# A change to a kernel

A Trainium2 kernel in raw Bass. Each change is traced through the code before it is run; then its result is given, and at the end why.

## The inputs

From the reference program:

~~~python
D_MODEL = 1024
BATCH = 1
SEQ = 256
DEPTH = 1
POOL_WIDTH = D_MODEL // 2
POOL_WINDOWS = (2, 4, 8, 16)
POOL_GROUPS = len(POOL_WINDOWS)
POOL_GC = POOL_WIDTH // POOL_GROUPS
HEAD_DIM = 64
ATTN_HEADS = (D_MODEL // 2) // HEAD_DIM
ATTN_WIDTH = ATTN_HEADS * HEAD_DIM
MOBA_BLOCK = 256
MOBA_TOPK = 3
QUERY_CHUNK = 64
ROPE_THETA = 500000.0
ROT_DIM = HEAD_DIM // 4
N_BRANCH = 2
IN_WIDTH = 2 * POOL_WIDTH + 4 * ATTN_WIDTH + N_BRANCH * D_MODEL
EPS = 1e-6
D_MIX = D_MODEL
RET_HEADS = 4
RET_DK = 128
RET_DV = 128
RET_CHUNK = 128
NSA_HEADS = 8
NSA_KV_GROUPS = 2
NSA_HPG = NSA_HEADS // NSA_KV_GROUPS
NSA_DH = 64
CMP_LEN = 32
CMP_STRIDE = 16
CMP_HID = 256
SEL_BLOCK = 64
SEL_TOPN = 16
WINDOW = 512
Q_BLOCK = 128
FORCED_SCORE = 1e9
ROPE_THETA_2 = 10000.0
PEER_HEADS = 8
PEER_NKEYS = 128
PEER_EXPERTS = PEER_NKEYS * PEER_NKEYS
PEER_TOPK = 16
PEER_DQ = 256
PEER_DHALF = PEER_DQ // 2
PEER_TOK_BLOCK = 128
NORM_EPS = 1e-6
KV_COLS = NSA_KV_GROUPS * NSA_DH
def setup_inputs(seed=0):
    out = dict(first_inputs(seed))
    for name, value in second_inputs(seed + 1).items():
        if name != "x":
            out[name + "_2"] = value
    return out
def setup_inputs(seed=0):
    import zlib
    import numpy as np
    out = dict(_drawn_inputs(seed))
    spreads = {}
    factors = {'b_ada': 8.0,
     'g_norm': 5.375,
     'pool_scale': 4.367,
     'b_ada_2': 3.038,
     'g_norm_mix_2': 7.641,
     'pe_cmp_k_2': 8.0,
     'pe_cmp_v_2': 7.079,
     'w_cmp_k1_2': 3.254,
     'b_cmp_k1_2': 8.0,
     'w_cmp_k2_2': 3.15,
     'b_cmp_v1_2': 40.959,
     'g_norm_ffn_2': 6.717,
     'g_norm_final_2': 7.839}
    for name, (base, spread) in spreads.items():
        noise = np.random.default_rng([zlib.crc32(name.encode()), seed]).standard_normal(out[name].shape)
        drawn = base * np.exp(spread * noise) if base else spread * noise
        out[name] = __import__('jax').numpy.asarray(drawn.astype(out[name].dtype))
    for name, factor in factors.items():
        out[name] = (out[name] * factor).astype(out[name].dtype)
    return out
~~~

## The kernel

This version passes the check below. Parts that the changes do not touch are left out, as marked.

~~~python
from contextlib import ExitStack
import numpy as np
import concourse.bass as bass
from concourse import mybir
F32 = mybir.dt.float32
F32R = mybir.dt.float32r
U32 = mybir.dt.uint32
ALU = mybir.AluOpType
ACT = mybir.ActivationFunctionType
AX = mybir.AxisListType.X
P = 128
T = 256
NT = T // P
D = 1024
C = D // P
# ... lines 16 to 18 left out
H = 8
NEG = -1e30
LOWEST = -3e38
NCMP = 15
K16 = 16
RAW = 4
SPLIT = 2
BATCH = 4
# ... lines 27 to 35 left out
STREAM = []
# ... lines 37 to 49 left out
AT = {(name, i): n for n, (name, i, _, _) in enumerate(STREAM)}
ADA = [n for n, s in enumerate(STREAM) if s[3] == "dve"]
ROWS = [n for n, s in enumerate(STREAM) if s[3] == "row"]
# ... lines 53 to 58 stand in the diff
def ada_after(order, done):
    out = []
    while done[0] < len(ADA) and ADA[done[0]] < order:
        out.append(ADA[done[0]])
        done[0] += 1
    return out
def steps():
# ... lines 66 to 73 stand in the diff
            high(*SPLIT_PANELS[SPLIT_PANELS.index((name, i)) + 1])
# ... lines 75 to 81 left out
    def heads(first, count, later):
        for i in range(count + 2):
# ... lines 84 to 93 left out
            if 1 <= i <= count:
                out.append(("pT", first + i - 1))
# ... lines 96 to 102 stand in the diff
    ada_after(AT[("in1", 2)], ada)
    high("in1", 2, (0,))
# ... lines 105 to 107 left out
    panel("in1", 3)
# ... lines 109 to 156 stand in the diff
    out.extend(("peerq", k) for k in range(8))
    out.extend(("peers", k) for k in range(8))
    return out
# ... lines 160 to 175 stand in the diff
        LAST_USE[AT[s[1], s[2]]] = s
    elif s[0] == "up":
# ... lines 178 to 182 left out
    elif s[0] == "peerq":
        LAST_USE[AT["wq", s[1] // 2]] = s
    elif s[0] == "peers":
# ... lines 186 to 199 stand in the diff
        UNIT_END[k] = part_count
BUFFER_BEFORE = [max([m for m in range(k) if HIGH_AT[m] == HIGH_AT[k]], default=None) for k in range(len(UNITS))]
def tables():
    f = np.float32
    tok = np.arange(T, dtype=f)
# ... lines 205 to 243 left out
def program(nc, d, out):
    offsets = d["offsets"]
    with ExitStack() as ctx:
# ... lines 247 to 250 left out
        sem = lambda name: ctx.enter_context(nc.semaphore(name))
        G = sb("G", P * T)
        ring = sb("ring", (RAW + 2 * SPLIT) * D)
        x = sb("x", NT * D)
        hT3 = sb("hT3", C * T)
# ... lines 256 to 261 left out
        TMP = SLOTS * PANEL
        HALF = PANEL // 2
# ... lines 264 to 267 left out
        places = {place: over(f"{place[0]}_{place[1]}_r", place[0], place[1] + (TMP if place[0] == "G" else 0), HALF)
                  for place in dict.fromkeys(HIGH_AT + SPLIT_ROWS)}
# ... lines 270 to 273 left out
        def view(tensor, off, *dims):
            n = int(np.prod(dims))
            v = tensor[:, off:off + n]
            if len(dims) == 1:
                return v
            names = "abcd"[:len(dims)]
            sizes = {names[k]: dims[k] for k in range(1, len(dims))}
            return v.rearrange(f"p ({' '.join(names)}) -> p {' '.join(names)}", **sizes)
# ... lines 282 to 285 left out
        tmp = lambda off, *dims: view(G, TMP + off, *dims)
        rtm = lambda off, *dims: view(ring, off, *dims)
# ... lines 288 to 293 left out
        cmpadd, cmpok = table("cmpadd", NT, NCMP), table("cmpok", NT, NCMP)
# ... lines 295 to 301 stand in the diff
        v_nat = tmp(4096, NT, 512)
        qkT = tmp(5120, 2, 4, T)
        za, eza = tmp(7168, NT, 512), tmp(8192, NT, 512)
        u_nat = tmp(9216, NT, 512)
# ... lines 306 to 319 stand in the diff
        kv_twice = view(hT3, 0, 4, NT, 2 * P)
        kvT = tmp(12800, 4, 2, T)
        egate = tmp(14848, NT, 24)
        blk = tmp(14912, 2, 16, 2 * NCMP)
        hidT = tmp(15872, 2, 2, 2 * NCMP)
# ... lines 325 to 331 stand in the diff
        rpt = [rtm(6912 + 384 * k, 384) for k in range(2)]
# ... lines 333 to 348 left out
        dummy = col(8)
# ... lines 350 to 357 stand in the diff
        v16, i16u = tmp(8192, NT, 16, K16), tmp(8704, NT, 16, K16)
        cand = tmp(9728, H, K16, K16)
# ... lines 360 to 368 left out
        w_low = [view(x, 512 * k, BATCH, P) for k in range(2)]
# ... lines 370 to 381 left out
        ps = [ctx.enter_context(nc.psum_tensor(f"bank{b}", [P, 512], F32)) for b in (0, 1, 6, 7)]
        ps = ps[0:2] + [pair[1 + b // 2][:, (b % 2) * 512:(b % 2) * 512 + 512] for b in range(4)] + ps[2:4]
# ... lines 384 to 404 left out
        x_ready = sem("x_ready")
        blk_ready, cmp_ready, cmpe, cmpp = sem("blk_ready"), sem("cmp_ready"), sem("cmpe"), sem("cmpp")
        ret_p, ret_done, gn_var, gn_rstd = sem("ret_p"), sem("ret_done"), sem("gn_var"), sem("gn_rstd")
# ... lines 408 to 410 left out
        raw_in = [sem(f"raw_in{k}") for k in range(RAW)]
# ... lines 412 to 418 stand in the diff
        x_saved, x_reloaded = sem("x_saved"), sem("x_reloaded")
# ... lines 420 to 426 left out
        def bank_to_fill(eng, s):
            b, _, before, _ = USE[s]
            if before:
                eng.wait_ge(freed[b], before)
            return ps[b]
        def bank_full(ins, s):
            ins.then_inc(full[USE[s][0]], 1)
        def bank_read(eng, s):
            b, n, _, _ = USE[s]
            eng.wait_ge(full[b], n)
            return ps[b]
        def bank_free(ins, s):
            ins.then_inc(freed[USE[s][0]], 1)
        def evacuated(eng, s):
            eng.wait_ge(freed[USE[s][0]], USE[s][3])
        def wait_panel(eng, n, halves=(0, 1)):
            for half in halves:
                eng.wait_ge(panel_in[n % SLOTS][half], 16 * (n // SLOTS + 1))
            return slot[n % SLOTS]
# ... lines 446 to 467 left out
        def unit_views(k):
            n, half = UNITS[k]
            at = (n % SLOTS) * PANEL
            if STREAM[n][0] in ("poolup", "attnup"):
                cols = slice(half * 512, (half + 1) * 512)
                raw_half, low = (view(v, at, 4, D)[:, :, cols] for v in (G, wq_low_r))
                words = HALF
            else:
                words = STREAM[n][2] // 2
                raw_half, low = (view(v, at + half * words, 4, words // 4) for v in (G, wq_low_r))
            high = view(places[HIGH_AT[k]], 0, 4, words // 4)
            return raw_half, high, low
        def unit_done(eng, k):
            if isinstance(UNIT_END[k], int):
                eng.wait_ge(split_part, UNIT_END[k])
            else:
# ... lines 484 to 493 stand in the diff
            at = (n % SLOTS) * PANEL + (h % 2) * HALF
            high = view(wq_high_r, ((h + 1) % 3) * HALF, HALF)
# ... lines 496 to 504 left out
        def _(sp):
# ... lines 506 to 508 left out
            for n, (name, i, cols, user) in enumerate(STREAM):
# ... lines 510 to 512 left out
                for half in range(2):
                    part = slice(half * (cols // 2), (half + 1) * (cols // 2))
                    sp.dma_start(slot[n % SLOTS][:, part], src[:, part]).then_inc(panel_in[n % SLOTS][half], 16)
# ... lines 516 to 558 left out
        def _(pool):
            pool.memset(half_neg, -0.5).then_inc(half_set, 1)
            pool.wait_ge(half_set, 1)
            pool.wait_ge(squares, 1)
# ... lines 563 to 577 stand in the diff
                for t in range(NT):
                    evacuated(pool, ("proj", "in2" if which < 4 else "in2b", 5 if which < 4 else None, t))
# ... lines 580 to 587 stand in the diff
            for j in range(P):
                pool.wait_ge(high_ready, j + 1)
                pool.tensor_tensor(wsplit[:, j % SPLIT, 1, :], raw[:, j % RAW, :], wsplit[:, j % SPLIT, 0, :].bitcast(F32),
                                   ALU.subtract).then_inc(low_ready, 1)
# ... lines 592 to 595 left out
        def _(act):
# ... lines 597 to 601 left out
            for t in range(NT):
                nc.scalar.activation(xn[0][:, t, :], xv[:, t, :], ACT.Copy, scale=rstd[:, t:t + 1]).then_inc(xn_ready, 1)
            act.wait_ge(row_full, 1)
            nc.scalar.activation(row, ps[6][0:1, :], ACT.Copy).then_inc(row_copied, 1)
# ... lines 606 to 614 left out
            def x0_high_part(t, half):
# ... lines 616 to 621 stand in the diff
                nc.scalar.activation(h_high[:, c, tok], hT[2][:, c, tok], ACT.Copy).then_inc(h_high_ready, 1)
# ... lines 623 to 628 stand in the diff
                nc.scalar.activation(high, raw_half, ACT.Copy).then_inc(split_high, 1)
            def query_high(h):
                n, raw_half, high, _ = wq_half(h)
# ... lines 632 to 634 left out
                elif h >= 3:
                    b, count, _, _ = USE[("peerq", h - 3)]
                    act.wait_ge(full[b], count)
                nc.scalar.activation(high, raw_half, ACT.Copy).then_inc(wq_high, 1)
            for s in STEPS:
                kind = s[0]
                if kind == "xT" and s[2] == 1:
                    src = bank_read(act, s)
                    blk_n, t, half = s[1:]
                    if half == 0:
                        act.wait_ge(mod_ready, blk_n + 1)
                    for c in range(4):
                        cc = 4 * half + c
                        ins = nc.scalar.activation(hT[blk_n][:, cc, t * P:(t + 1) * P], src[:, c * P:(c + 1) * P],
                                                   ACT.Identity, scale=modA[:, blk_n, cc:cc + 1],
                                                   bias=modB[:, blk_n, cc:cc + 1])
                    bank_free(ins, s)
# ... lines 652 to 659 stand in the diff
                    unit_high(s[1])
                elif kind == "proj":
                    _, name, i, t = s
                    if name == "in1" and i in (2, 3):
                        pass
                    elif name == "in1" and i in (4, 0):
                        src = bank_read(act, s)
                        dst = v_nat if i == 4 else u_nat
# ... lines 668 to 712 left out
                elif kind == "poolT":
                    src = bank_read(act, s)
                    bank_free(nc.scalar.activation(dT[:, 2 * s[1]:2 * s[1] + 2, :],
# ... lines 716 to 728 stand in the diff
                elif kind == "hid":
# ... lines 730 to 761 left out
                elif kind == "peers":
                    src = bank_read(act, s)
                    t, part = divmod(s[1], 4)
                    bank_free(nc.scalar.activation(s_all[:, t, 4 * part:4 * part + 4, :],
                                                   src[:, :].rearrange("p (g n) -> p g n", g=4), ACT.Copy), s)
                if kind == "wout":
                    _, b, half, t = s
                    k, c = 4 * b + 2 * half + t, slice(half * 512, (half + 1) * 512)
                    act.wait_ge(x_added, k + 1)
# ... lines 771 to 779 stand in the diff
                    act.dma_start(w2v, d["w2v"]).then_inc(w2_in, 16)
            def high(n):
                act.wait_ge(raw_in[n % RAW], 16 * (n // RAW + 1))
                nc.scalar.activation(wsplit[:, n % SPLIT, 0, :], raw[:, n % RAW, :], ACT.Copy).then_inc(high_ready, 1)
# ... lines 784 to 792 left out
            def copy_low(m):
# ... lines 794 to 796 left out
                nc.scalar.activation(w_low[m % 2], wpair[m % 2][:, :, 1, :], ACT.Copy).then_inc(w_low_copied, 1)
            def keep_weights(m):
# ... lines 799 to 801 left out
                nc.scalar.activation(Gv[:, lo:P, m * BATCH:(m + 1) * BATCH], src[:, lo:P, :], ACT.Copy).then_inc(w_copied, 1)
# ... lines 803 to 836 left out
        def _(pe_):
# ... lines 838 to 843 left out
            def project(s, lhs, rhs, cols):
                bank = bank_to_fill(pe_, s)
                n = len(lhs)
                for c in range(n):
                    ins = mm(bank[:, 0:cols], lhs[c], rhs[c], start=(c == 0), stop=(c == n - 1))
                bank_full(ins, s)
# ... lines 850 to 875 left out
            make_row()
# ... lines 877 to 903 stand in the diff
                    continue
                if kind == "ada":
# ... lines 906 to 910 left out
                    gate = (name == "ada1" and i >= 4) or (name == "ada2" and i in (4, 5))
# ... lines 912 to 922 left out
                elif kind == "proj" and s[1] == "in1":
                    _, name, i, t = s
                    if t == 0:
                        outs = [(bank_to_fill(pe_, (*s[:3], tt)), slice(tt * P, (tt + 1) * P), (*s[:3], tt)) for tt in range(NT)]
# ... lines 927 to 944 stand in the diff
                    transposes(s, [qk_nat[:, qk, t, c * P:(c + 1) * P] for c in range(4)])
                elif kind == "rT":
                    _, qk, t = s
# ... lines 948 to 1036 left out
                elif kind == "upT":
                    t = s[1]
                    pe_.wait_ge(y_pool_ready, t + 1)
# ... lines 1040 to 1050 stand in the diff
                        pe_.wait_ge(merged_ready, t + 1)
# ... lines 1052 to 1075 stand in the diff
                    w = wait_panel(pe_, AT[("cmpk" if kv == 0 else "cmpv", None)]).rearrange("p (c n) -> p c n", c=16)
                    bank = bank_to_fill(pe_, s)
# ... lines 1078 to 1129 left out
                elif kind == "retO":
                    h = s[1]
                    pe_.wait_ge(ret_p, h + 1)
# ... lines 1133 to 1138 stand in the diff
                    mm(ps[5][:, c], r[:, P:T], v_nat[:, 0, c], start=True, stop=False, skip_group_check=True)
                    mm(ps[5][:, c], r[:, T:3 * P], v_nat[:, 1, c], start=False, stop=True, skip_group_check=True)\
                        .then_inc(ret_done, 1)
# ... lines 1142 to 1146 left out
                elif kind == "cmpO":
# ... lines 1148 to 1150 left out
                    mm(ps[6 + t][:, :], pcT[:, t, :], vbd.rearrange("p h e -> p (h e)"), start=False, stop=False,
                       skip_group_check=True)
# ... lines 1153 to 1265 left out
        def _(dve):
# ... lines 1267 to 1272 left out
            def block_variance(b, t):
# ... lines 1274 to 1279 left out
                else:
                    link(ts(ss[:, t:t + 1], sqx[:, t, 0:1], sqx[:, t, 1:2], 1.0 / D, ALU.add, ALU.mult))
                    ts(ss[:, t:t + 1], ss[:, t:t + 1], EPS, None, ALU.add).then_inc(var_ready, 1)
            def normed(b, t):
# ... lines 1284 to 1290 stand in the diff
                    dve.sem_inc(mod_ready, 1)
# ... lines 1292 to 1368 left out
            def head_norm(hh):
                k = hh % 2
                dve.wait_ge(sexp, hh + 1)
                link(nc.vector.reciprocal(rs[:, k, :], sm[:, k, :]))
                b = pbuf[k]
                h = hh % 8
                gi = None if hh < 8 else 3 * h + (1 if hh < 16 else 2)
                for lo, hi, t in ((0, P, 0), (P, 3 * P, 1)):
                    if gi is None:
                        ins = ts(b[:, lo:hi], b[:, lo:hi], rs[:, k, t:t + 1], None, ALU.mult)
                    else:
                        ins = ts(b[:, lo:hi], b[:, lo:hi], rs[:, k, t:t + 1], egate[:, t, gi:gi + 1], ALU.mult, ALU.mult)
                ins.then_inc(snorm, 1)
# ... lines 1382 to 1412 left out
            for s in STEPS:
# ... lines 1414 to 1501 left out
                elif kind == "cmpS":
# ... lines 1503 to 1512 left out
                    else:
                        ins.then_inc(cmp_ready, 1)
                        dve.wait_ge(cmpe, 2)
                        for tq in range(NT):
# ... lines 1517 to 1521 left out
                            link(tt(cs, cs, g0, ALU.mult))
# ... lines 1523 to 1530 stand in the diff
                elif kind == "ret":
                    h = s[1]
                    src = bank_read(dve, s)
                    if h >= 2:
                        dve.wait_ge(ret_done, h - 1)
# ... lines 1536 to 1568 left out
                elif kind == "wout":
# ... lines 1570 to 1578 left out
                    if b == 0:
                        tt(xg[:, t, c], xv[:, t, c], gfin[:, c], ALU.mult).then_inc(xg_ready, 1)
                    elif half == 0:
                        query_low(t)
                elif kind == "var":
# ... lines 1584 to 1589 stand in the diff
                        nc.vector.tensor_copy(merged[1][:, t, 512:D], ps[6 + t][:, :]).then_inc(merged_ready, 1)
                    dve.wait_ge(merged_ready, 2 * NT)
                    dve.sem_inc(o_freed, 2)
                elif kind == "gn":
                    dve.wait_ge(ret_done, 4)
# ... lines 1595 to 1602 left out
                    ts(cs.rearrange("p (t h) -> p t h", t=NT), bnv[:, :, :, 1], EPS, None, ALU.add).then_inc(gn_var, 1)
# ... lines 1604 to 1804 left out
~~~

## The check

Each version is built for the chip and then run in the instruction-level simulator with its race detector on. The run must end, and the outputs must be finite and agree with the reference within bounds. A version can fail by a data race, a semaphore race, a deadlock, NaN or inf, wrong values, a read of memory that it has not written, or a refusal by the build. The simulator fills memory that was never written with NaN and refuses most reads of bytes that still belong to an earlier tile. The race detector takes semaphore waits and drains, with what follows from them, as order. Queue order serves between TensorE's matmuls and transposes, except in the row-tile case below; on another engine it does not order a compute instruction's write after an earlier compute instruction's read, whatever the distance. It also counts as data races, when nothing orders them, two engines on one PSUM bank and 32-partition quadrant, reads included; two matmuls from different row tiles of one tiling mode into one bank and quadrant; and two Pool instructions in which different Q7 cores both read or both write the same 16 partitions, the cores being counted from each operand's start partition. A wait on an engine's compute instruction covers its earlier compute instructions. Most reads of SBUF or PSUM bytes last written under another tensor's name are refused, padding included.

## Change 1, to the kernel above

~~~diff
--- before.py
+++ after.py
@@ -53,6 +53,9 @@
 START = 3
 BLOCK_ONE = sum(n < AT["out1", 0] for n in ADA)
 SPLIT_PANELS = [("in1", i) for i in (2, 3, 4, 5, 0, 1, 6, 7, 8, 9)]
+SPLIT_PANELS += [("poolup", None), ("attnup", None), ("out1", 0), ("out1", 1), ("in2", 5), ("in2b", None), ("in2", 4)]
+SPLIT_PANELS += [("in2", i) for i in range(4)] + [("out2", 0), ("out2", 1)]
+BY_ROWS = [("out1", 0), ("out1", 1), ("in2", 5), ("in2b", None), ("in2", 4), ("out2", 0), ("out2", 1)]
 UNITS = [(AT[p], half) for p in SPLIT_PANELS for half in range(2)]
 UNIT = {u: k for k, u in enumerate(UNITS)}
 IN1_LATER = [("in1", 5), ("in1", 0), ("in1", 1), ("in1", 6), ("in1", 7), ("in1", 8), ("in1", 9)]
@@ -66,8 +69,6 @@
     out, ada = [], [0]
     def high(name, i, halves=(0, 1)):
         out.extend(("high", UNIT[AT[name, i], half]) for half in halves)
-    def low(name, i, halves=(0, 1)):
-        out.extend(("low", UNIT[AT[name, i], half]) for half in halves)
     def panel(name, i):
         sums = ada_after(AT[(name, i)], ada)
         if name == "in1" and i != 9:
@@ -96,7 +97,10 @@
             if i >= 2:
                 out.append(("pv", first + i - 2))
     def turn_over(b, between):
-        out.extend([("wout", b, 0, 0), ("wout", b, 0, 1), ("wout", b, 1, 0), ("var", b, 0), ("norm", b, 0), ("wout", b, 1, 1),
+        out.extend([("wout", b, 0, 0), ("wout", b, 0, 1)])
+        if b == 0:
+            out.append(("high", 29))
+        out.extend([("wout", b, 1, 0), ("var", b, 0), ("norm", b, 0), ("wout", b, 1, 1),
                     ("xT", b + 1, 0, 0), ("var", b, 1), ("xT", b + 1, 0, 1), ("norm", b, 1)])
         out.extend(between)
         out.extend(("xT", b + 1, 1, half) for half in range(2))
@@ -109,48 +113,52 @@
     panel("in1", 4)
     out.extend(("qkT", qk, t) for qk in range(2) for t in range(NT))
     later = [[("panel", *p)] for p in IN1_LATER]
-    later[6] = [("poolT", 0), ("poolT", 1)] + later[6]
-    later += [[("pool", 0), ("pool", 1)], [("upT", 0), ("upT", 1), ("up", "poolup", 0, 0), ("up", "poolup", 0, 1)]]
+    later[6] = [("poolT", 0), ("poolT", 1), ("high", 20)] + later[6]
+    later += [[("pool", 0), ("pool", 1), ("high", 21)],
+              [("upT", 0), ("upT", 1), ("high", 22), ("up", "poolup", 0, 0), ("up", "poolup", 1, 0)]]
     heads(0, H, later)
     out.append(("y",))
     for n in ada_after(AT[("poolup", None)], ada):
         out.append(("ada", n))
-    out.extend(("up", "poolup", 1, half) for half in range(2))
+    out.append(("high", 23))
+    out.extend(("up", "poolup", t, 1) for t in range(NT))
     out.extend(("oT", t) for t in range(NT))
-    out.extend(("up", "attnup", t, half) for t in range(NT) for half in range(2))
+    out.extend([("high", 24), ("high", 25)])
+    out.extend(("up", "attnup", t, half) for half in range(2) for t in range(NT))
     for n in ada_after(AT[("out1", 0)], ada):
         out.append(("ada", n))
     out.extend(("mT", 0, t, half) for t in range(NT) for half in range(2))
-    turn_over(0, [("proj", "in2", 5, 0)])
-    for item in [("proj", "in2", 5, 1)] + [("ada", n) for n in ada_after(AT[("in2", 5)], ada)]:
-        out.append(item)
+    out.extend([("high", 26), ("high", 27), ("high", 28)])
+    turn_over(0, [("xlow", 0), ("proj_head", "in2", 5, 0)])
+    out.extend([("xlow", 1), ("xout",)])
+    out.extend(("high", k) for k in range(30, 34))
+    out.extend(("proj", "in2", 5, t) for t in range(NT))
     panel("in2b", None)
     panel("in2", 4)
-    out.append(("kvT", 2))
-    out.extend(("nqT", t) for t in range(NT))
+    out.extend([("high", 34), ("high", 35), ("kvT", 2), ("kvT", 0), ("kvT", 1), ("unit", 34), ("nqT", 0), ("nqT", 1), ("kvT", 3),
+                ("high", 36)])
     n = ADA[-1]
     heads(8, 2 * H, [
-        [("half", "in2", 0, 0)],
-        [("kvT", 0), ("kvT", 1)],
-        [("blk", 0), ("half", "in2", 0, 1), ("blk", 1)],
+        [("unit", 35), ("half", "in2", 0, 0), ("half", "in2", 0, 1), ("blk", 0), ("blk", 1), ("high", 37)],
         [("hid", 0)],
-        [("half", "in2", 1, 0)],
+        [("unit", 36), ("high", 38)],
+        [("unit", 37), ("half", "in2", 1, 0), ("half", "in2", 1, 1), ("high", 39)],
         [("hid", 1)],
-        [("half", "in2", 1, 1)],
-        [("hidT", 0), ("hidT", 1), ("kvT", 3)],
-        [("half", "in2", 2, 0), ("cmpK",), ("cmpV",), ("sum", n, 0)],
-        [("rT", 0, 0), ("rT", 0, 1), ("rT", 1, 0), ("rT", 1, 1), ("cmpS", 0), ("cmpS", 1), ("cmpVrep",)],
-        [("half", "in2", 2, 1), ("sum", n, 1), ("sum", n, 2)],
-        [("ret", 0), ("ret", 1), ("cmpT", 0), ("cmpT", 1), ("sum", n, 3)],
-        [("half", "in2", 3, 0), ("retO", 0), ("retO", 1), ("ret", 2), ("ret", 3), ("cmpO", 0), ("cmpO", 1), ("sum", n, 4)],
-        [("retO", 2), ("retO", 3), ("gn",)],
-        [("half", "in2", 3, 1), ("gate", 0)],
-        [("mT", 1, 0, 0)],
+        [("unit", 38), ("high", 40)],
+        [("rT", 0, 0), ("rT", 0, 1), ("hidT", 0), ("hidT", 1), ("sum", n, 0)],
+        [("unit", 39), ("half", "in2", 2, 0), ("half", "in2", 2, 1), ("high", 41), ("sum", n, 1)],
+        [("rT", 1, 0), ("rT", 1, 1), ("cmpK",), ("cmpV",), ("sum", n, 2)],
+        [("unit", 40), ("high", 42), ("sum", n, 3)],
+        [("cmpS", 0), ("cmpS", 1), ("cmpVrep",), ("sum", n, 4)],
+        [("unit", 41), ("half", "in2", 3, 0), ("half", "in2", 3, 1), ("high", 43), ("sum", n, 5)],
+        [("ret", 0), ("ret", 1), ("cmpT", 0), ("cmpT", 1), ("sum", n, 6)],
+        [("retO", 0), ("retO", 1), ("ret", 2), ("ret", 3), ("cmpO", 0), ("cmpO", 1), ("sum", n, 7)],
+        [("retO", 2), ("retO", 3), ("gn",), ("high", 44)],
+        [("gate", 0), ("mT", 1, 0, 0), ("high", 45)],
         [("wout_head", 0)],
         [("gate", 1)]])
     out.extend([("o",), ("mT", 1, 1, 0), ("wout_head", 1)])
     out.extend(("mT", 1, t, 1) for t in range(NT))
-    out.extend(("sum", n, c) for c in range(5, C))
     for n in ada_after(AT[("out2", 0)], ada):
         out.append(("ada", n))
     turn_over(1, [])
@@ -160,16 +168,26 @@
 STEPS = steps()
 USE, full_count, freed_count, turn = {}, [0] * 8, [0] * 8, 0
 for s in STEPS:
-    if s[0] in ("pv", "cmpO", "retO", "var", "norm", "y", "o", "gn", "gate", "blk", "sum", "high", "low") or s in USE:
+    if s[0] in ("pv", "cmpO", "retO", "var", "norm", "y", "o", "gn", "gate", "blk", "sum", "xlow", "xout", "high") or s in USE:
         continue
+    opened = [s]
     if s[0] == "wout_head":
-        bank, s = 4 + s[1], ("wout", 1, 0, s[1])
-    else:
-        bank = turn % 4
-        turn += 1
-    USE[s] = (bank, full_count[bank] + 1, freed_count[bank], freed_count[bank] + 1)
-    full_count[bank] += 1
-    freed_count[bank] += 1
+        opened = [("wout", 1, 0, s[1])]
+    elif s[0] == "unit":
+        opened = [("proj", *STREAM[UNITS[s[1]][0]][0:2], t) for t in range(NT)]
+    elif s[0] == "proj_head":
+        opened = [("proj", *s[1:])]
+    for s in opened:
+        if s in USE:
+            continue
+        if opened[0] in ((("wout", 1, 0, t)) for t in range(NT)) or (s[0] == "proj" and s[1] == "in2" and s[2] < 4):
+            bank = 4 + s[3]
+        else:
+            bank = turn % 4
+            turn += 1
+        USE[s] = (bank, full_count[bank] + 1, freed_count[bank], freed_count[bank] + 1)
+        full_count[bank] += 1
+        freed_count[bank] += 1
 LAST_USE = {}
 for s in STEPS:
     if s[0] == "proj":
@@ -186,14 +204,17 @@
         LAST_USE[AT["subkeys", None]] = s
 HIGH_AT = [("hT3", 0), ("G", 14336), ("G", 7168), ("hT3", 0), ("G", 14336), ("G", 7168), ("G", 12288)]
 HIGH_AT += [(("hT3", 0), ("G", 14336), ("G", 2048))[k % 3] for k in range(13)]
-SPLIT_ROWS = [("ring", 5632), ("G", 0)]
-POOL_UNITS = [k for k, (n, _) in enumerate(UNITS) if STREAM[n][0] == "in1"]
-DVE_UNITS = [k for k in range(len(UNITS)) if k not in POOL_UNITS]
+HIGH_AT += [("ring", 1536), ("hT3", 0), ("G", 9216), ("ring", 1536)]
+HIGH_AT += [("hT3", 0), ("G", 7168), ("ring", 1536), ("G", 12288)]
+HIGH_AT += [("G", 2048), ("G", 7168), ("G", 12288), ("ring", 1536), ("G", 5120), ("ring", 5632)]
+HIGH_AT += [("G", 2048), ("G", 7168), ("ring", 1536), ("hT3", 0), ("G", 7168), ("ring", 1536), ("hT3", 0), ("G", 7168)]
+HIGH_AT += [("G", 2048), ("hT3", 0), ("G", 5120), ("ring", 5632)]
+SPLIT_ROWS = [("ring", 5632), ("G", 0), ("ring", 3584), ("G", 5120)]
 UNIT_END, part_count = {}, 0
 for k, (n, half) in enumerate(UNITS):
     if STREAM[n][0] in ("poolup", "attnup"):
         UNIT_END[k] = ("up", STREAM[n][0], 1, half)
-    elif half == 1:
+    elif half == 1 or STREAM[n][0:2] in BY_ROWS:
         UNIT_END[k] = LAST_USE[n]
     else:
         part_count += 1
@@ -295,7 +316,12 @@
         acc = [view(tab, n_tab + 512 * k, 512) for k in range(2)]
         xv = view(x, 0, NT, D)
         hT = [tmp(0, C, T), tmp(0, C, T), view(hT3, 0, C, T)]
-        x0_high, x0_low = (view(places[p], 0, C, T) for p in SPLIT_ROWS)
+        x0_high, x0_low = (view(places[p], 0, C, T) for p in SPLIT_ROWS[:2])
+        x1_high, x1_low = (view(places[p], 0, C, T) for p in (("ring", 3584), ("G", 0)))
+        up_high = [view(places["ring", 5632], 1024 * k, 4, T) for k in range(2)]
+        up_rows_low = [view(places["G", 0], 1024 * k, 4, T) for k in range(2)]
+        mT_high = [view(places[p], 0, C, T) for p in (("G", 5120), ("ring", 3584))]
+        mT_low = [view(places[p], 0, C, T) for p in (("ring", 5632), ("G", 0))]
         xn = [tmp(12288, NT, D), tmp(9216, NT, D), tmp(9216, NT, D)]
         row = view(G, TMP + 2048, 512)[0:1, :]
         qk_nat = tmp(2048, 2, NT, 512)
@@ -306,14 +332,12 @@
         zp, ezp = tmp(10240, NT, 512), tmp(11264, NT, 512)
         em = tmp(12288, 2, NT, D)
         merged = [tmp(2048, NT, D), rtm(1536, NT, D)]
-        mT = [tmp(5120, C, T), rtm(3584, C, T)]
         pbuf = [rtm(384 * k, 384) for k in range(2)]
         ptbuf = [rtm(768 + 384 * k, 384) for k in range(2)]
         band = rtm(1536, NT, 4, T)
         wgrp = rtm(3584, 4, P)
         pscale = rtm(4096, 512)
         dT = rtm(4608, 4, T)
-        upT = [rtm(5632, 4, T), rtm(6656, 4, T)]
         ropet = rtm(7680, 512)
         nq_nat, nqT = tmp(9216, NT, 512), tmp(10240, 4, T)
         kv_nat = tmp(11264, NT, 6, P)
@@ -325,7 +349,7 @@
         kcT = tmp(15992, 2, 2, NCMP)
         vcomp = tmp(16056, 2, 64)
         vbd = rtm(5632, H, 64)
-        hid_nat = rtm(1536, 2, 2, P)
+        hid_nat = tmp(4096, 2, 2, P)
         cmps = rtm(6144, NT, H, NCMP)
         pc = rtm(6400, NT, H, 16)
         pcT = rtm(6656, NT, P)
@@ -350,8 +374,7 @@
         sq = col(4)
         sqx, sqg = col(NT, 2), col(NT, 2)
         v_pair, r_pair = col(NT, 2), col(NT, 2)
-        xg = tmp(11264, NT, D)
-        xg_squares = tmp(13312, NT, D)
+        xg = tmp(14336, NT, D)
         assert s_at[0] <= 736, s_at[0]
         qpT = tmp(0, 16, T)
         s_all = tmp(4096, NT, 16, P)
@@ -412,7 +435,9 @@
         high_ready, low_ready, up_low = sem("high_ready"), sem("low_ready"), sem("up_low")
         wq_high, wq_low, wq_done = sem("wq_high"), sem("wq_low"), sem("wq_done")
         x0_high_ready, x0_low_ready = sem("x0_high_ready"), sem("x0_low_ready")
-        split_high, split_low, split_low_pool, split_part = (sem(f"split_{k}") for k in ("high", "low", "low_pool", "part"))
+        split_high, split_low, split_part = (sem(f"split_{k}") for k in ("high", "low", "part"))
+        up_high_ready, m_high_ready = sem("up_high_ready"), sem("m_high_ready")
+        x1_high_ready, x1_low_ready = sem("x1_high_ready"), sem("x1_low_ready")
         h_high_ready, h_low_ready = sem("h_high_ready"), sem("h_low_ready")
         col_done, gelu_done = sem("col_done"), sem("gelu_done")
         picks_copied, w_added, w_low_copied = sem("picks_copied"), sem("w_added"), sem("w_low_copied")
@@ -484,10 +509,10 @@
                 b, count, _, _ = USE[UNIT_END[k]]
                 eng.wait_ge(full[b], count)
         def wait_low(eng, k):
-            if k in POOL_UNITS:
-                eng.wait_ge(split_low_pool, 4 * (POOL_UNITS.index(k) + 1))
-            else:
-                eng.wait_ge(split_low, DVE_UNITS.index(k) + 1)
+            eng.wait_ge(split_low, 4 * (k + 1))
+        turned = [s for s in STEPS if s[0] == "mT"]
+        def turned_high(eng, s):
+            eng.wait_ge(m_high_ready, turned.index(s) + 1)
         def wq_half(h):
             n = AT[("wq", h // 2)]
             part = slice((h % 2) * HALF, (h % 2 + 1) * HALF)
@@ -563,15 +588,19 @@
             pool.tensor_scalar(ss, ss, 1.0 / D, EPS, ALU.mult, ALU.add).then_inc(var_ready, 1)
             pool.wait_ge(var_ready, 1)
             pool.tensor_tensor(rstd, ss, half_neg[:, 0:2], ALU.pow).then_inc(rstd_ready, 1)
-            for u in POOL_UNITS:
+            def unit_low(u):
                 pool.wait_ge(split_high, u + 1)
                 raw_half, high, low = unit_views(u)
                 for c in range(4):
                     pool.tensor_tensor(low[:, c, :], raw_half[:, c, :], high[:, c, :].bitcast(F32), ALU.subtract)\
-                        .then_inc(split_low_pool, 1)
+                        .then_inc(split_low, 1)
+            for u in range(30):
+                unit_low(u)
             for t in range(NT):
                 pool.wait_ge(var_ready, 2 + t)
                 pool.tensor_tensor(r_pair[:, t], v_pair[:, t], half_neg[:, 0:2], ALU.pow).then_inc(rstd_ready, 1)
+            for u in range(30, 34):
+                unit_low(u)
             evacuated(pool, ("proj", "in2", 5, 0))
             pool.memset(kcT, 0.0)
             for kind, which in ((2, 2), (0, 0), (1, 1), (3, 4)):
@@ -580,8 +609,12 @@
                     src = kv_nat[:, t, which, :].rearrange("p (g e) -> p g e", g=2)
                     pool.tensor_copy(kv_twice[:, kind, t, :].rearrange("p (g r e) -> p g r e", g=2, r=2),
                                      src.unsqueeze(2).to_broadcast([P, 2, 2, 64])).then_inc(twice_ready, 1)
+            for u in range(34, 44):
+                unit_low(u)
             pool.wait_ge(gn_var, 1)
             pool.tensor_tensor(rr, cs, half_neg, ALU.pow).then_inc(gn_rstd, 1)
+            for u in range(44, 46):
+                unit_low(u)
             for t in range(NT):
                 pool.wait_ge(var_ready, 4 + t)
                 pool.tensor_tensor(rstd[:, t:t + 1], ss[:, t:t + 1], half_neg[:, 0:1], ALU.pow).then_inc(rstd_ready, 1)
@@ -616,6 +649,10 @@
                 evacuated(act, ("xT", 0, t, half))
                 c, tok = slice(4 * half, 4 * half + 4), slice(t * P, (t + 1) * P)
                 nc.scalar.activation(x0_high[:, c, tok], hT[0][:, c, tok], ACT.Copy).then_inc(x0_high_ready, 1)
+            def x1_high_part(t, half):
+                evacuated(act, ("xT", 1, t, half))
+                c, tok = slice(4 * half, 4 * half + 4), slice(t * P, (t + 1) * P)
+                nc.scalar.activation(x1_high[:, c, tok], hT[1][:, c, tok], ACT.Copy).then_inc(x1_high_ready, 1)
             def high_part(t, half):
                 evacuated(act, ("xT", 2, t, half))
                 c, tok = slice(4 * half, 4 * half + 4), slice(t * P, (t + 1) * P)
@@ -623,6 +660,12 @@
             def unit_high(k):
                 n, half = UNITS[k]
                 wait_panel(act, n, (0, 1) if STREAM[n][0] in ("poolup", "attnup") else (half,))
+                if k == 27:
+                    evacuated(act, ("up", "poolup", 1, 1))
+                if k == 44:
+                    evacuated(act, ("ret", 3))
+                if k == 45:
+                    act.wait_ge(ret_done, 4)
                 if BUFFER_BEFORE[k] is not None:
                     unit_done(act, BUFFER_BEFORE[k])
                 raw_half, high, _ = unit_views(k)
@@ -652,8 +695,12 @@
                     if blk_n == 0:
                         for q in range(NT):
                             x0_high_part(q, half)
+                    if blk_n == 1:
+                        x1_high_part(1, half)
                     if blk_n == 2:
                         high_part(1, half)
+                elif kind == "xT" and s[1] == 1:
+                    x1_high_part(0, s[3])
                 elif kind == "xT" and s[1] == 2:
                     high_part(0, s[3])
                 elif kind == "high":
@@ -716,13 +763,13 @@
                                                    src[:, :].rearrange("p (g n) -> p g n", g=2), ACT.Copy), s)
                 elif kind in ("oT", "upT"):
                     src = bank_read(act, s)
-                    dst = upT[1 if kind == "oT" else 0][:, :, s[1] * P:(s[1] + 1) * P]
-                    bank_free(nc.scalar.activation(dst, src[:, :].rearrange("p (c n) -> p c n", c=4), ACT.Copy), s)
+                    dst = up_high[1 if kind == "oT" else 0][:, :, s[1] * P:(s[1] + 1) * P]
+                    nc.scalar.activation(dst, src[:, :].rearrange("p (c n) -> p c n", c=4), ACT.Copy).then_inc(up_high_ready, 1)
                 elif kind == "mT":
                     src = bank_read(act, s)
                     _, b, t, half = s
-                    dst = mT[b][:, 4 * half:4 * half + 4, t * P:(t + 1) * P]
-                    bank_free(nc.scalar.activation(dst, src[:, :].rearrange("p (c n) -> p c n", c=4), ACT.Copy), s)
+                    dst = mT_high[b][:, 4 * half:4 * half + 4, t * P:(t + 1) * P]
+                    nc.scalar.activation(dst, src[:, :].rearrange("p (c n) -> p c n", c=4), ACT.Copy).then_inc(m_high_ready, 1)
                     if s == ("mT", 1, 1, 1):
                         for h in range(2):
                             query_high(h)
@@ -771,9 +818,9 @@
                     ins = nc.scalar.activation(xn[1][:, t, c], xv[:, t, c], ACT.Square, accum_out=sqx[:, t, half:half + 1])
                     if b == 0:
                         act.wait_ge(xg_ready, k + 1)
-                        ins = nc.scalar.activation(xg_squares[:, t, c], xg[:, t, c], ACT.Square, accum_out=sqg[:, t, half:half + 1])
+                        ins = nc.scalar.activation(ps[4 + 2 * half + t][:, :], xg[:, t, c], ACT.Square, accum_out=sqg[:, t, half:half + 1])
                     ins.then_inc(squares_b, 1)
-                if s == ("norm", 0, 1):
+                if s == ("proj", "in2", 4, 1):
                     act.wait_ge(x_ready, NT)
                     act.dma_start(gateA, d["gate2"].partition_broadcast(P)).then_inc(gateA_in, 16)
                     act.dma_start(w2k, d["w2k"]).then_inc(w2_in, 16)
@@ -877,27 +924,59 @@
             row_columns()
             start_columns(2)
             def products(k, outs, x_high, x_low, chunk, x_ready):
-                n, half = UNITS[k]
                 _, w_high, w_low = unit_views(k)
-                cols = w_high.shape[-1]
-                first, last = chunk == 0, UNIT_END[k] in STEPS
+                begins, ends = chunk == 0, UNIT_END[k] in STEPS
                 pe_.wait_ge(split_high, k + 1)
                 x_ready(0)
                 for o, tok, _ in outs:
                     for c in range(4):
-                        mm(o[:, 0:cols], x_high[:, chunk + c, tok], w_high[:, c, :], start=(first and c == 0), stop=False)
+                        mm(o, x_high[:, chunk + c, tok], w_high[:, c, :], start=(begins and c == 0), stop=False,
+                           skip_group_check=True)
                 x_ready(1)
                 for o, tok, _ in outs:
                     for c in range(4):
-                        mm(o[:, 0:cols], x_low[:, chunk + c, tok], w_high[:, c, :], start=False, stop=False)
+                        mm(o, x_low[:, chunk + c, tok], w_high[:, c, :], start=False, stop=False, skip_group_check=True)
                 wait_low(pe_, k)
                 for o, tok, step in outs:
                     for c in range(4):
-                        ins = mm(o[:, 0:cols], x_high[:, chunk + c, tok], w_low[:, c, :], start=False, stop=(last and c == 3))
-                    if last:
+                        ins = mm(o, x_high[:, chunk + c, tok], w_low[:, c, :], start=False, stop=(ends and c == 3),
+                                 skip_group_check=True)
+                    if ends:
                         bank_full(ins, step)
-                if not last:
+                if not ends:
                     ins.then_inc(split_part, 1)
+            def row_high(units, o, tok, x_high, x_ready):
+                for k in units:
+                    half = UNITS[k][1]
+                    _, w_high, w_low = unit_views(k)
+                    pe_.wait_ge(split_high, k + 1)
+                    x_ready(half, 0)
+                    for c in range(4):
+                        mm(o, x_high[:, 4 * half + c, tok], w_high[:, c, :], start=(half == 0 and c == 0), stop=False,
+                           skip_group_check=True)
+                    wait_low(pe_, k)
+                    for c in range(4):
+                        mm(o, x_high[:, 4 * half + c, tok], w_low[:, c, :], start=False, stop=False, skip_group_check=True)
+            def row_low(units, o, tok, x_low, x_ready):
+                for k in units:
+                    half = UNITS[k][1]
+                    _, w_high, _ = unit_views(k)
+                    x_ready(half, 1)
+                    for c in range(4):
+                        ins = mm(o, x_low[:, 4 * half + c, tok], w_high[:, c, :], start=False, stop=(half == 1 and c == 3),
+                                 skip_group_check=True)
+                return ins
+            def x1_ready(t):
+                def wait(half, low):
+                    pe_.wait_ge(x1_low_ready if low else x1_high_ready, t + 1 if low else 2 * t + half + 1)
+                return wait
+            def m_ready(b, t):
+                def wait(half, low):
+                    if low:
+                        evacuated(pe_, ("mT", b, t, half))
+                    else:
+                        turned_high(pe_, ("mT", b, t, half))
+                return wait
             for s in STEPS:
                 kind = s[0]
                 if s in opening:
@@ -927,18 +1006,31 @@
                         for half in range(2):
                             def x_ready(low):
                                 pe_.wait_ge(x0_low_ready if low else x0_high_ready, 1 + half if low else 2 + 2 * half)
-                            products(UNIT[AT[name, i], half], outs, x0_high, x0_low, 4 * half, x_ready)
-                elif kind == "proj":
+                            products(UNIT[AT[name, i], half], [(o[:, :], tok, step) for o, tok, step in outs],
+                                     x0_high, x0_low, 4 * half, x_ready)
+                elif kind == "unit":
+                    k = s[1]
+                    n, half = UNITS[k]
+                    name, i = STREAM[n][0:2]
+                    outs = []
+                    for t in range(NT):
+                        step = ("proj", name, i, t)
+                        bank = bank_to_fill(pe_, step) if half == 0 else ps[USE[step][0]]
+                        outs.append((bank[:, :], slice(t * P, (t + 1) * P), step))
+                    def x_ready(low):
+                        pass
+                    products(k, outs, x1_high, x1_low, 4 * half, x_ready)
+                elif kind == "proj_head" or (kind == "proj" and (s[1], s[2]) in BY_ROWS):
                     _, name, i, t = s
-                    b = 0 if name == "in1" else 1
-                    n = AT[(name, i)]
-                    if (name, i) in (("in1", 2), ("in2", 5)):
-                        for half in range(2):
-                            evacuated(pe_, ("xT", b, t, half))
-                    w = wait_panel(pe_, n)
-                    cols = 280 if name == "in2b" else 512
-                    wv = w[:, 0:C * cols].rearrange("p (c n) -> p c n", c=C)
-                    project(s, [hT[b][:, c, t * P:(t + 1) * P] for c in range(C)], [wv[:, c, :] for c in range(C)], cols)
+                    step = ("proj", name, i, t)
+                    n, tok, cols = AT[(name, i)], slice(t * P, (t + 1) * P), 280 if name == "in2b" else 512
+                    units = [UNIT[n, half] for half in range(2)]
+                    if kind == "proj_head":
+                        row_high(units, bank_to_fill(pe_, step)[:, 0:cols], tok, x1_high, x1_ready(t))
+                    else:
+                        if (name, i, t) != ("in2", 5, 0):
+                            row_high(units, bank_to_fill(pe_, step)[:, 0:cols], tok, x1_high, x1_ready(t))
+                        bank_full(row_low(units, ps[USE[step][0]][:, 0:cols], tok, x1_low, x1_ready(t)), step)
                 elif kind == "qkT":
                     _, qk, t = s
                     evacuated(pe_, ("proj", "in1", 2 + qk, t))
@@ -1040,11 +1132,17 @@
                     transposes(s, [zp[:, t, c * P:(c + 1) * P] for c in range(4)])
                 elif kind == "up":
                     _, name, t, half = s
-                    src = upT[0 if name == "poolup" else 1]
-                    evacuated(pe_, ("upT" if name == "poolup" else "oT", t))
-                    w = wait_panel(pe_, AT[(name, None)]).rearrange("p (c n) -> p c n", c=4)
-                    project(s, [src[:, c, t * P:(t + 1) * P] for c in range(4)],
-                            [w[:, c, half * 512:(half + 1) * 512] for c in range(4)], 512)
+                    if t == 0:
+                        turns, place = ("upT", 0) if name == "poolup" else ("oT", 1)
+                        outs = [(bank_to_fill(pe_, ("up", name, tt, half))[:, :], slice(tt * P, (tt + 1) * P), ("up", name, tt, half))
+                                for tt in range(NT)]
+                        def x_ready(low):
+                            if low:
+                                for tt in range(NT):
+                                    evacuated(pe_, (turns, tt))
+                            else:
+                                pe_.wait_ge(up_high_ready, 2 + 2 * place)
+                        products(UNIT[AT[name, None], half], outs, up_high[place], up_rows_low[place], 0, x_ready)
                 elif kind == "mT":
                     _, b, t, half = s
                     if b == 0 and half == 0:
@@ -1052,24 +1150,21 @@
                     elif b == 1:
                         pe_.wait_ge(ret_merged if half == 0 else merged_ready, t + 1 if half == 0 else NT + t + 1)
                     transposes(s, [merged[b][:, t, (4 * half + c) * P:(4 * half + c + 1) * P] for c in range(4)])
-                elif kind == "wout_head" or (kind == "wout" and s[1:3] == (1, 0)):
-                    head, t = kind == "wout_head", s[-1]
-                    step = ("wout", 1, 0, t)
-                    evacuated(pe_, ("mT", 1, t, 0 if head else 1))
-                    w = wait_panel(pe_, AT["out2", 0]).rearrange("p (c n) -> p c n", c=C)
-                    bank = bank_to_fill(pe_, step) if head else ps[USE[step][0]]
-                    for c in range(0 if head else 4, 4 if head else C):
-                        ins = mm(bank[:, :], mT[1][:, c, t * P:(t + 1) * P], w[:, c, :], start=(c == 0), stop=(c == C - 1),
-                                 skip_group_check=True)
-                    if not head:
-                        bank_full(ins, step)
+                elif kind == "wout_head":
+                    t = s[1]
+                    o, tok, units = bank_to_fill(pe_, ("wout", 1, 0, t))[:, :], slice(t * P, (t + 1) * P), [UNIT[AT["out2", 0], 0]]
+                    row_high(units, o, tok, mT_high[1], m_ready(1, t))
+                    row_low(units, o, tok, mT_low[1], m_ready(1, t))
                 elif kind == "wout":
                     _, b, half, t = s
-                    if half == 0:
-                        evacuated(pe_, ("mT", b, t, 0))
-                        evacuated(pe_, ("mT", b, t, 1))
-                    w = wait_panel(pe_, AT[(f"out{b + 1}", half)]).rearrange("p (c n) -> p c n", c=C)
-                    project(s, [mT[b][:, c, t * P:(t + 1) * P] for c in range(C)], [w[:, c, :] for c in range(C)], 512)
+                    units = [UNIT[AT[f"out{b + 1}", half], part] for part in range(2)]
+                    tok = slice(t * P, (t + 1) * P)
+                    if s[1:3] == (1, 0):
+                        units, o = units[1:], ps[USE[s][0]][:, :]
+                    else:
+                        o = bank_to_fill(pe_, s)[:, :]
+                    row_high(units, o, tok, mT_high[b], m_ready(b, t))
+                    bank_full(row_low(units, o, tok, mT_low[b], m_ready(b, t)), s)
                 elif kind == "hid":
                     kv = s[1]
                     pe_.wait_ge(blk_ready, kv + 1)
@@ -1133,6 +1228,7 @@
                     if h == 0:
                         for t in range(NT):
                             evacuated(pe_, ("proj", "in2", 2, t))
+                            evacuated(pe_, ("proj", "in2", 3, t))
                     r = rpt[h % 2]
                     c = slice(h * P, (h + 1) * P)
                     mm(ps[4][:, c], r[:, 0:P], v_nat[:, 0, c], start=True, stop=True, skip_group_check=True)
@@ -1284,7 +1380,6 @@
                 dve.wait_ge(rstd_ready, 2 + 2 * b + t)
                 if b == 0:
                     ts(xn[1][:, t, :], xg[:, t, :], r_pair[:, t, 1:2], None, ALU.mult).then_inc(xn_ready, 1)
-                    ts(xv[:, t, :], xg[:, t, :], r_pair[:, t, 0:1], None, ALU.mult).then_inc(x_ready, 1)
                 else:
                     ts(xn[2][:, t, :], xv[:, t, :], rstd[:, t:t + 1], None, ALU.mult).then_inc(xn_ready, 1)
                 if t == NT - 1:
@@ -1523,8 +1618,10 @@
                             link(tt(pc[:, tq, :, 0:NCMP], cmps[:, tq], cs.unsqueeze(2).to_broadcast([P, H, NCMP]), ALU.mult))
                         dve.sem_inc(cmpp, 1)
                 elif kind == "score":
+                    if s[1] > 8:
+                        head_norm(s[1] - 1)
                     head_mask(s[1])
-                    if s[1] not in (0, 8):
+                    if 1 <= s[1] < 8:
                         head_norm(s[1] - 1)
                     if s[1] in (7, 23):
                         head_norm(s[1])
@@ -1584,6 +1681,29 @@
                     block_variance(*s[1:])
                 elif kind == "norm":
                     normed(*s[1:])
+                elif kind == "xlow":
+                    t = s[1]
+                    tok = slice(t * P, (t + 1) * P)
+                    dve.wait_ge(x1_high_ready, 2 * t + 2)
+                    for half in range(2):
+                        evacuated(dve, ("xT", 1, t, half))
+                    tt(x1_low[:, :, tok], hT[1][:, :, tok], x1_high[:, :, tok].bitcast(F32), ALU.subtract).then_inc(x1_low_ready, 1)
+                elif kind == "xout":
+                    for t in range(NT):
+                        ts(xv[:, t, :], xg[:, t, :], r_pair[:, t, 0:1], None, ALU.mult).then_inc(x_ready, 1)
+                elif kind in ("oT", "upT"):
+                    src = bank_read(dve, s)
+                    place, tok = 1 if kind == "oT" else 0, slice(s[1] * P, (s[1] + 1) * P)
+                    dve.wait_ge(up_high_ready, 2 * place + s[1] + 1)
+                    bank_free(tt(up_rows_low[place][:, :, tok], src[:, :].rearrange("p (c n) -> p c n", c=4),
+                                 up_high[place][:, :, tok].bitcast(F32), ALU.subtract), s)
+                elif kind == "mT":
+                    _, b, t, half = s
+                    src = bank_read(dve, s)
+                    c, tok = slice(4 * half, 4 * half + 4), slice(t * P, (t + 1) * P)
+                    turned_high(dve, s)
+                    bank_free(tt(mT_low[b][:, c, tok], src[:, :].rearrange("p (c n) -> p c n", c=4),
+                                 mT_high[b][:, c, tok].bitcast(F32), ALU.subtract), s)
                 elif kind == "o":
                     dve.wait_ge(pv_done, 24)
                     for t in range(NT):
~~~

### Trace

1. Hunks in order.
- SPLIT_PANELS grows to 23 panels, so UNITS has 46 entries. BY_ROWS is new and `low` steps are removed.
- `turn_over` gains `("high", 29)`. The step list gains `high`, `unit`, `proj_head`, `xlow` and `xout`.
- USE: in2 0..3 and `wout_head` go to banks 4+t.
- HIGH_AT gains 26 places. SPLIT_ROWS gains ring 3584 and G 5120.
- Views: x1_high/x1_low, up_high/up_rows_low and mT_high/mT_low appear. hid_nat moves to tmp 4096, xg to tmp 14336, and xg_squares goes.
- Semaphores: split_low is now Pool's alone. up_high_ready, m_high_ready and the x1 pair are added.
- Pool runs `unit_low` over 0..29, 30..33, 34..43, 44..45.
- ACT writes the high parts, and the squares go to ps[4+2*half+t]. DVE writes the low parts.
- PE gets `products`, `row_high` and `row_low`.
- DVE moves the xv write to `xout`.

2. Counts of split_high and split_low. The waits are `split_high, k + 1` and `split_low, 4 * (k + 1)`, so ACT must issue highs in rising k. in1 8's panel issues 18 and 19, then later[6] gives 20, then 21, 22, 23, 24, 25, 26, 27, 28. `turn_over` gives 29, then 30..33, 34, 35, 36, and the heads give 37..45 in order. Pool's ranges are contiguous with four increments each: unit 0 gives 4, unit 30 gives 124, unit 45 gives 184. The counts agree.

3. x1_high_ready. PE waits `2 * t + half + 1`. ACT issues (0,0), (0,1), (1,0), (1,1), giving 1..4. `xlow` 0 waits for 2, and `xlow` 1 waits for 4 after xT (1,1,·). x1_low is G 0, the same bytes as hT[1] = tmp(0). DVE overwrites in place, element for element, only after `x1_high_ready` says ACT has read. Closed.

4. m_high_ready. `turned.index(s) + 1` follows STEPS order: (0,0,0), (0,0,1), (0,1,0), (0,1,1), (1,0,0), (1,1,0), (1,0,1), (1,1,1). ACT issues in the same order. DVE reads the bank after `turned_high(dve, s)`, so ACT and DVE do not meet on one bank. The Trainium skill counts read against read as a collision, and this wait prevents it. up_high_ready does the same for upT/oT, with 2 * place + t + 1 giving 1, 2, 3, 4.

5. Squares to PSUM: `ps[4 + 2 * half + t]`, fp32, written by ACT, which is legal. The next PE writer of ps[4+t] is unit 34, which waits on split_high 35, a later ACT instruction. That covers the squares in ps[4] and ps[5].

6. retO against the new banks 4 and 5: PE now waits for in2 2 and in2 3 to be evacuated before writing ps[4] and ps[5]. Closed by `evacuated(pe_, ("proj", "in2", 3, t))`.

7. Places, with tmp offsets; HALF is 2048 words, since a place holds a (C, T) view.
- Unit 20 (ring 1536..3584) covers `band`. ACT's poolT step has waited on PE's full count first.
- Unit 22 (G 9216..11264) covers u_nat and zp. ACT's upT read waits for PE's transposes of zp.
- Unit 25 and then 29 use G 7168. `unit_done(25)` is the full count of wout (0,0,1), which precedes `("high", 29)` in STEPS.
- Unit 28 (G 2048) covers merged[0]. ACT's mT (0,1,1) read orders it.
- Unit 32 (G 5120) covers mT_high[0], and unit 33 (ring 5632) covers mT_low[0]. ACT waits on x_added 4, after DVE consumed PE's last wout.
- Unit 44 has `evacuated(act, ("ret", 3))`, and unit 45 has `ret_done, 4`.
- hid_nat (4096..4608) lies under v_nat. hidT is transposed one iteration before in2 2's last unit, so the bank's full count orders v_nat's write.

8. Unit 30 remains. Counting HIGH_AT: 7 + 13 = 20 entries, then 20..23, 24..27, then 28 = G 2048, 29 = G 7168, 30 = ("G", 12288). SPLIT_PANELS index 15 is ("in2b", None), so unit 30 is its first half. With 280 columns the high part is (4, 280), that is 1120 words at tmp 12288..13408.

Question: what else lives there between high 30 and in2b's last product? Buffer 27 is covered by `unit_done`. kvT starts at 12800, but PE's kvT steps follow in2b. kv_nat = tmp(11264, NT, 6, P) spans 1536 words, 11264..12800. Its t = 1 rows start at 11264 + 768 = 12032. `which` 2 and 3 of t = 1 are 12288..12544. These bytes are the first 256 words of unit 30's chunk c = 0.

9. Who writes kv_nat[:, 1, 2:4], and when? Pool's line `evacuated(pool, ("proj", "in2" if which < 4 else "in2b", 5 if which < 4 else None, t))` before reading `kv_nat[:, t, which, :]` shows that which 0..3 come from in2 5's evacuation. The evacuation lines themselves are left out, so its engine (ACT or DVE) is not seen. STEPS now reads `("high", k) for k in range(30, 34)`, then `("proj", "in2", 5, t)`, then `panel("in2b", None)`. So kv_nat for t = 1 is written when in2 5 t = 1 is full, while in2b's products that need unit 30 come afterwards.

10. Is there an order between this write and unit 30's readers? Pool reads the high part in `low[:, c, :], raw_half[:, c, :], high[:, c, :].bitcast(F32)` for u = 30, after split_high 31. PE's in2 5 t = 1 runs row_high over units 28 and 29, so it waits only for split_low 116 and 120. Its full count therefore says nothing of Pool's unit 30. PE's in2b reads of w_high[30] come later in PE order, so the full count of in2 5 t = 1 cannot cover them. Nothing printed makes in2b wait for that evacuation either. The rotation gives in2b 0 and in2b 1 other banks than in2 5 1, so `bank_to_fill` waits on older uses.

If DVE evacuates, its write also meets ACT's write of high 30 unordered. If ACT evacuates, Pool's and PE's reads stay unordered. A wait hidden in the left-out evacuation would have to be for in2b's end, which those unchanged lines had no cause to contain. Where PE reads after the evacuation, it would take kv values as weights, under G's name rather than the place's.

11. Would the old version meet this? It loaded in2b's weights straight from the slot and had nothing at 12288 during in2 5. The overlap is new. xg's move off 11264..13312 clears that neighbour, but kv_nat stayed.

12. Remaining places. Unit 37 (hT3) follows kv_twice: PE's kvT 3 precedes score 8 on PE, though the order inside `heads` is left out. Unit 42 (G 2048) follows rT (1,1) by one iteration. The stream order is left out; the passing version already let in2 3 and out2 0 load before all sums were done, which speaks against a slot cycle. xg (14336..16384) is read by `xout` before blk and egate are written, as those follow in2b and in2 0.

13. Weighing: the overlap of unit 30 with kv_nat is certain from the offsets, and no printed wait orders the evacuation against Pool's and PE's reads of that place. On every schedule the detector should see an unordered pair. A refused read of bytes last written under G is the next possibility, on schedules where PE's second token block reads late. The forecast is a data race around in2 5's evacuation and unit 30.

Verdict before the run: it fails with a data race (chance of passing: 10 in 100).

### Result

The version failed with a data race.

~~~text
RaceCondition: Single-core race (core 0)
WRITE(G) without proper synchronization with prior op READ(G_12288_r_55) which is PE instruction #939, but this WRITE is only synchronized with PE instructions through #938.
Prior Instruction I-4638 :  PE Matmult wait:S[x1_high_ready]>=1 out=[dt.float32@bank0_set:[[512, 128], [1, 280]]] in=[dt.float32r@G_12288_r_55_set:[[2048, 128], [1, 280]], dt.float32r@ring_3584_r_62_set:[[2048, 128], [1, 128]]] start_tensor_calc=True stop_tensor_calc=False tile_size=(128, 128) tile_position=(0, 0) 
Current Instruction I-12717 : DVE TensorTensor out=[dt.float32@G_set+28672:[[32768, 128], [64, 2], [1, 32]]] in=[dt.float32@banks2_set+768:[[1024, 128], [64, 2], [1, 32]], dt.float32@tab_set+320:[[3556, 128], [0, 2], [1, 32]]] op=AluOpType.mult 
~~~

## Trying a fix

Steps 8 to 10 found this. `G_set+28672` is TMP 16384 plus 12288, the `kv_nat` rows of t = 1, written by DVE when `in2` 5 is full. PE #939 is an `in2b` read of unit 30. Unit 30 needs a place that no earlier panel's evacuation writes between its fill and its last read.

~~~diff
--- before.py
+++ after.py
@@ -207,5 +207,5 @@
 HIGH_AT += [("ring", 1536), ("hT3", 0), ("G", 9216), ("ring", 1536)]
 HIGH_AT += [("hT3", 0), ("G", 7168), ("ring", 1536), ("G", 12288)]
-HIGH_AT += [("G", 2048), ("G", 7168), ("G", 12288), ("ring", 1536), ("G", 5120), ("ring", 5632)]
+HIGH_AT += [("G", 2048), ("G", 7168), ("G", 9216), ("ring", 1536), ("G", 5120), ("ring", 5632)]
 HIGH_AT += [("G", 2048), ("G", 7168), ("ring", 1536), ("hT3", 0), ("G", 7168), ("ring", 1536), ("hT3", 0), ("G", 7168)]
 HIGH_AT += [("G", 2048), ("hT3", 0), ("G", 5120), ("ring", 5632)]
~~~

Unit 30 then fills 9216 to 10336, over `xn[1]`, whose last transposes ACT has seen full before `high` 30. `nq_nat` and `nqT` come there only from `in2` 4 on, after PE's `in2b` products. `unit_done(22)` is long satisfied and `G` 9216 is already a place, so no space is added. The risk is a left-out scratch user or a later overlap in the second block that this fault hid. Chance of passing: 57 in 100.

The patched version passed the check.

The run confirms that unit 30's place was the fault; the patched version was not run on a chip. The patch cures it: the high part no longer shares words with `kv_nat`. The wait before `high` 30 changes from `unit_done(27)` to `unit_done(22)`, and no overlap of work is given up. That `nq_nat` and `nqT` are first written "only from `in2` 4 on" rests on left-out evacuation lines; the passing run reports nothing against it. No other place to mend shows in the printed lines.

## Why change 1 failed

Rule, from the check: a DVE write needs a wait covering PE's earlier reads of those bytes, and of PE's own instructions a full count covers only those up to the one that raised it. Before the change no such wait was needed, since in2b's weights were read straight from their slot and the evacuation wrote bytes that PE did not read as weights.

On a chip the engines are unsynchronized except through semaphores, as the Trainium skill says, so PE can multiply kv values as weights: harm, not run.

The trace in hindsight. Step 10 decided it, on the offsets of steps 8 and 9, and both hold. Step 9 left the evacuating engine open; the message settles it as DVE. Step 10's claim that no hidden wait exists rested on left-out lines, and the message confirms it. The companion pairs of step 10, ACT's write and Pool's reads of unit 30 against the same evacuation, are not reported, so the message, which names one pair, neither confirms nor denies them; moving the place takes them away in the patched version too. Steps 7 and 12 also lean partly on left-out lines; the passing run raises nothing there.

To carry over. When a prefetched operand is given a place inside a shared arena, compare its word range with every buffer that may be written or still read between its fill and its last read, by each token block, and name the wait that orders each overlap.
